# A change to a kernel

A Trainium2 kernel in raw Bass. Each change is traced through the code before it is run; then its result is given, and at the end why.

## The inputs

From the reference program:

~~~python
D_MODEL = 1024
BATCH = 1
SEQ = 256
DEPTH = 1
MEM_LEN = 256
MOBA_HEADS = 8
MOBA_HEAD_DIM = 64
MOBA_BLOCK = 256
MOBA_TOPK = 3
FOX_HEADS = 8
FOX_HEAD_DIM = 64
MEM_HEADS = 4
MEM_HEAD_DIM = 128
Q_BLOCK = 128
ROPE_THETA = 500000.0
ROPE_FRACTION_DIV = 4
N_BRANCHES = 3
D_FF = ((-((-8 * D_MODEL) // 3)) + 255) // 256 * 256
NORM_EPS = 1e-6
MOBA_WIDTH = MOBA_HEADS * MOBA_HEAD_DIM
FOX_WIDTH = FOX_HEADS * FOX_HEAD_DIM
MEM_WIDTH = MEM_HEADS * MEM_HEAD_DIM
IN_SIZES = (MOBA_WIDTH,) * 3 + (FOX_WIDTH,) * 3 + (FOX_HEADS, MEM_WIDTH) + (D_MODEL,) * N_BRANCHES
D_IN = sum(IN_SIZES)
DEPTH_2 = 2
N_MIXERS = 4
N_HEADS = 8
HEAD_DIM = D_MODEL // N_HEADS
ROPE_THETA_2 = 10000.0
HG_CHUNK = 64
DA_HALF = HEAD_DIM // 2
NSA_GROUPS = 2
NSA_HPG = N_HEADS // NSA_GROUPS
CMP_BLOCK = 32
CMP_STRIDE = 16
SLC_BLOCK = 64
SLC_TOPK = 16
WINDOW = 512
NSA_Q_BLOCK = 64
D_FF_2 = 2816
N_EXPERTS = 8
TOP_K = 2
D_FF_EXPERT = 3584
MOE_BLOCK = 128
LN_EPS = 1e-5
NEG = -1e30
FORCE = 1e9
def setup_inputs(seed=0):
    out = dict(first_inputs(seed))
    for name, value in second_inputs(seed + 1).items():
        if name != "x":
            out[name + "_2"] = value
    return out
def setup_inputs(seed=0):
    import zlib
    import numpy as np
    out = dict(_drawn_inputs(seed))
    spreads = {}
    factors = {'g_q_moba': 3.436,
     'g_k_moba': 3.294,
     'g_q_fox': 2.888,
     'g_k_fox': 3.195,
     'g_q_mem': 7.426,
     'g_k_mem': 5.38,
     'g_mem': 3.672,
     'hg_lb_2': 8.0,
     'hg_norm_g_2': 8.0,
     'da_norm_g_2': 8.0}
    for name, (base, spread) in spreads.items():
        noise = np.random.default_rng([zlib.crc32(name.encode()), seed]).standard_normal(out[name].shape)
        drawn = base * np.exp(spread * noise) if base else spread * noise
        out[name] = jnp.asarray(drawn.astype(out[name].dtype))
    for name, factor in factors.items():
        out[name] = (out[name] * factor).astype(out[name].dtype)
    return out
~~~

## The kernel

This version passes the check below. Parts that the changes do not touch are left out, as marked.

~~~python
import math
from contextlib import ExitStack
import numpy as np
import concourse.bass as bass
from concourse import mybir
F32 = mybir.dt.float32
FR = mybir.dt.float32r
U16 = mybir.dt.uint16
BF16 = mybir.dt.bfloat16
ALU = mybir.AluOpType
ACT = mybir.ActivationFunctionType
AX = mybir.AxisListType
D = 1024
S = 256
FF = 2816
FFE = 3584
NE = 8
NEG = -1e30
# ... lines 19 to 28 stand in the diff
C_RM = 384
C_RD = 448
# ... lines 31 to 38 stand in the diff
    r = np.arange(128)
    c[:, C_ID:C_ID + 128] = np.eye(128)
    c[:, C_TRIU:C_TRIU + 128] = r[:, None] <= r[None, :]
    c[:, C_CAUS:C_CAUS + 128] = np.where(r[None, :] > r[:, None], NEG, 0.0)
# ... lines 43 to 46 left out
    pos = np.arange(S, dtype=np.float32)
# ... lines 48 to 51 left out
    for t in range(2):
        a = ang[128 * t:128 * t + 128]
        c[:, C_RM + 32 * t:C_RM + 32 * t + 32] = np.concatenate([np.cos(a), np.cos(a), -np.sin(a), np.sin(a)], 1)
# ... lines 55 to 60 stand in the diff
class Stream:
    def __init__(self, e, own):
        self.e, self.own, self.n, self.seen = e, own, 0, {}
    def wait_ge(self, s, v):
        if v > 0 and self.seen.get(s.name, 0) < v:
            self.seen[s.name] = v
            self.e.wait_ge(s, v)
    def step(self, instruction):
        instruction.then_inc(self.own, 1)
        self.n += 1
        return self.own, self.n
class Banks:
# ... lines 73 to 75 left out
        self.full, self.out, self.last = {}, {}, [None] * 8
    def put(self, name, b, full=None, out=None):
        if full is None:
            self.n_full[b] += 1
            full = (self.s_full[b], self.n_full[b])
        if out is None:
            self.n_out[b] += 1
            out = (self.s_out[b], self.n_out[b])
        self.full[name], self.out[name], self.last[b] = full, out, out
        return full[0]
def build(nc, I, table, out):
    ctx = ExitStack()
    with ctx:
        def sb(name, shape, dt=F32):
            return ctx.enter_context(nc.sbuf_tensor(name, shape, dt))
        ring = sb("ring", [128, NSLOT, 4096])
        H = sb("H", [128, 2, D])
        XH = sb("XH", [128, 8, S], FR)
        XL = sb("XL", [128, 8, S], FR)
        HH, HL = (x[:, :, :].rearrange("p a n -> p (a n)").rearrange("p (t d) -> p t d", t=2) for x in (XH, XL))
        CT = sb("CT", [128, C_KEEP])
        with ExitStack() as part:
            LEVM = part.enter_context(nc.sbuf_tensor("LEVM", [128, 1024], U16))
        PO = sb("PO", [128, 2, CAP], FR)
# ... lines 100 to 107 left out
        LAMB = sb("LAMB", [128, 256])
        BFG = sb("BFG", [128, 8])
        WFG = sb("WFG", [128, 8, 8])
# ... lines 111 to 118 stand in the diff
            AR1 = part.enter_context(nc.sbuf_tensor("AR1", [128, 18 * 1024], F32))
            YH = part.enter_context(nc.sbuf_tensor("YH", [128, 4, S], FR))
            YL = part.enter_context(nc.sbuf_tensor("YL", [128, 4, S], FR))
# ... lines 122 to 124 left out
            AR3 = part.enter_context(nc.sbuf_tensor("AR3", [128, 14 * 1024 + 512], F32))
        with ExitStack() as part:
# ... lines 127 to 135 stand in the diff
                LZ = part2.enter_context(nc.sbuf_tensor("LZ", [128, 2, D], F32))
                LT = part2.enter_context(nc.sbuf_tensor("LT", [128, 4, 512], F32))
            EH = pt("EH", [128, 8, CAP], FR)
            EL = pt("EL", [128, 8, CAP], FR)
# ... lines 140 to 145 stand in the diff
            return ctx.enter_context(nc.semaphore(name))
        s_ring = [sem(f"s_ring{i}") for i in range(NSLOT + 1)]
        s_full = [sem(f"s_full{i}") for i in range(8)]
        s_out = [sem(f"s_out{i}") for i in range(8)]
        s_hi, s_lo, s_used = sem("s_hi"), sem("s_lo"), sem("s_used")
        s_colh, s_cols = sem("s_colh"), sem("s_cols")
        s_ms, s_rs, s_z, s_za = sem("s_ms"), sem("s_rs"), sem("s_z"), sem("s_za")
        s_ssq, s_ss1, s_sq = sem("s_ssq"), sem("s_ss1"), sem("s_sq")
        s_gn, s_rope = sem("s_gn"), sem("s_rope")
        s_tanh, s_mgp, s_mg = sem("s_tanh"), sem("s_mgp"), sem("s_mg")
# ... lines 156 to 162 stand in the diff
        s_gth, s_gg, s_ggp, s_osq, s_od = (sem(n) for n in ("s_gth", "s_gg", "s_ggp", "s_osq", "s_od"))
        s_lam, s_lme, s_rx, s_ru, s_mix, s_dsq, s_doo = (sem(n) for n in ("s_lam", "s_lme", "s_rx", "s_ru", "s_mix", "s_dsq", "s_doo"))
        s_hh, s_hl, s_rt, s_rte, s_mk, s_one, s_most, s_pos, s_gw = (sem(n) for n in ("s_hh", "s_hl", "s_rt", "s_rte", "s_mk", "s_one", "s_most", "s_pos", "s_gw"))
        s_po, s_eh, s_el, s_pot, s_zh, s_zl, s_add, s_h8 = (sem(n) for n in ("s_po", "s_eh", "s_el", "s_pot", "s_zh", "s_zl", "s_add", "s_h8"))
        s_pe, s_act, s_dve, s_pool = sem("s_pe"), sem("s_act"), sem("s_dve"), sem("s_pool")
        o_p2, o_mm, o_mv, o_act, o_dve = sem("o_p2"), sem("o_mm"), sem("o_mv"), sem("o_act"), sem("o_dve")
        o_w = [sem(f"o_w{i}") for i in range(3)]
        banks = Banks(s_full, s_out)
        T = {}
        ident = CT[:, C_ID:C_ID + 128]
        triu = CT[:, C_TRIU:C_TRIU + 128]
# ... lines 174 to 180 stand in the diff
        def cols(name, c0, c1):
# ... lines 182 to 189 stand in the diff
                for c in range(0, n, 512):
                    m = min(512, n - c)
                    ls += [cols(g, c, c + m), cols(u, c, c + m)] + held
                    held = [rows(d, c // 128, (c + m) // 128)]
# ... lines 194 to 204 left out
        WL_E += [cols("da_w_out_2", 0, 512), cols("da_w_out_2", 512, 1024)]
# ... lines 206 to 215 stand in the diff
        SLOT = [i % NSLOT for i in range(N_PRE)]
        for m in range(len(WL_M)):
            SLOT.append(NSLOT if m % 4 == 3 else (N_PRE + m % 4) % NSLOT)
        USE = [SLOT[0:i].count(SLOT[i]) for i in range(len(WL))]
        BEFORE = [max((j for j in range(i) if SLOT[j] == SLOT[i]), default=-1) for i in range(len(WL))]
        PIECES, PLACE, AFTER, LAST_OF = [], [], [], []
# ... lines 222 to 242 left out
        def piece(k):
            i, t0, t1 = PIECES[k]
            n = WL[i][4]
            m = (t1 - t0) * n
            b, at = PLACE[k]
            return slot(i)[:, t0 * n:t1 * n], HIS[b][:, at:at + m], LOS[b][:, at:at + m]
        def slot(i):
            return ring[:, SLOT[i], :] if SLOT[i] < NSLOT else ring4[:, :]
# ... lines 251 to 253 left out
        LEVS = AR1[:, 4096:5120]
        GATE = [ar(AR1, 2048, 2, D), ar(AR1, 0, 2, D), ar(AR1, 0, 2, D)]
        MRG = ar(AR1, 4096, 2, D)
        QT = {n: ar(AR1, 6144 + 1024 * i, 4, S) for i, n in enumerate(("qm", "km", "qf", "kf", "qc", "kc"))}
# ... lines 258 to 289 left out
        for s, at in enumerate([("km", 0), ("km", 2), ("vm", 0), ("vm", 2), ("g20", 0), ("g20", 2)]):
# ... lines 291 to 293 left out
        for s, at in enumerate([("g00", 0), ("g00", 2), ("g01", 0), ("g01", 2), ("b0", 0), ("b0", 2), ("g10", 0), ("g10", 1), ("g10", 2), ("g10", 3)]):
# ... lines 295 to 321 left out
        def pe_program(e):
            pe = Stream(e, s_pe)
            at = [0]
            def room(b):
                if banks.last[b] is not None:
                    pe.wait_ge(*banks.last[b])
            def next_piece(name, key):
                k = at[0]
                at[0] += 1
                i, t0, t1 = PIECES[k]
                assert WL[i][:2] == (name, key), (WL[i][:2], name, key)
                pe.wait_ge(s_lo, k + 1)
                _, hi, lo = piece(k)
                return hi.rearrange("p (t n) -> p t n", t=t1 - t0), lo.rearrange("p (t n) -> p t n", t=t1 - t0), (s_used, k + 1)
            def mm3(o, xh, xl, wh, wl, start, stop):
                e.matmul(o, xh, wh, start=start, stop=False)
                e.matmul(o, xh, wl, start=False, stop=False)
                return e.matmul(o, xl, wh, start=False, stop=stop)
            def turn4(b, src, name, **kw):
                for j in range(3):
                    e.transpose(PS[b][:, 128 * j:128 * j + 128], src[:, 128 * j:128 * j + 128], ident)
                e.transpose(PS[b][:, 384:512], src[:, 384:512], ident).then_inc(banks.put(name, b, **kw), 1)
# ... lines 344 to 726 left out
            for i, n in enumerate(DA_ITEMS):
                c0 = 1024 * ("q", "k", "v").index(n[1]) + 512 * int(n[2])
# ... lines 729 to 737 left out
            room(4)
            pe.wait_ge(s_one, 1)
            pe.wait_ge(s_mk, 1)
# ... lines 741 to 814 stand in the diff
                pe.wait_ge(s_zl, 2 * ex + q + 1)
                pe.wait_ge(s_pot, 2 * ex + 1)
                e.matmul(PS[b][:, :], POT[:, tt, :], ZH[:, cs], start=True, stop=False)
                e.matmul(PS[b][:, :], POT[:, tt, :], ZL[:, cs], start=False, stop=True).then_inc(banks.put(("cb", ex, k), b, out=(s_add, 4 * ex + k + 1)), 1)
            for q in range(2):
                gather(0, q)
# ... lines 821 to 848 stand in the diff
            pe = Stream(e, s_pe)
            def mm(o, l, r, a, b):
                return e.matmul(o, l, r, start=a, stop=b)
            pe.wait_ge(s_add, 4 * NE)
            for ex in range(NE):
                pe.wait_ge(o_p2, ex + 2)
# ... lines 855 to 881 left out
                for k in range(4):
                    tt, cs = k // 2, slice(512 * (k % 2), 512 * (k % 2) + 512)
                    mm(PS[k][:, :], P2T[:, tt, :], ZO[:, cs], True, True).then_inc(o_mm, 1)
                pe.wait_ge(o_mv, 9 * ex + 9)
        def act_program(e):
# ... lines 887 to 900 left out
            def piece_done():
                done[0] += 1
                split_to(done[0] + 3)
# ... lines 904 to 1105 left out
            def pieces_done(n):
                for _ in range(n):
                    piece_done()
# ... lines 1109 to 1232 left out
            for tt in range(2):
# ... lines 1234 to 1237 left out
                e.activation(HH[:, tt, :], H[:, tt, :], ACT.Copy).then_inc(s_hh, 1)
            a.wait_ge(s_rt, 1)
            for tt in range(2):
                e.activation(E2[:, tt:tt + 1], MX8[:, tt, 1:2], ACT.Exp, bias=NM8[:, tt:tt + 1])
            for tt in range(2):
                e.activation(LG8[:, tt, :], LG8[:, tt, :], ACT.Exp, bias=NM8[:, tt:tt + 1]).then_inc(s_rte, 1)
# ... lines 1244 to 1296 stand in the diff
            for tt in range(2):
# ... lines 1298 to 1314 left out
        def dve_program(e):
            v = Stream(e, s_dve)
            at = [0]
            def split_to(k):
                while at[0] <= min(k, NP - 1):
                    n = at[0]
                    at[0] += 1
                    src, hi, lo = piece(n)
# ... lines 1323 to 1325 left out
            def pieces_done(n=1):
                for _ in range(n):
                    done[0] += 1
                    split_to(done[0] + 2)
# ... lines 1330 to 1787 left out
            tri = CT[:, C_TRI8:C_TRI8 + 64].rearrange("p (a b) -> p a b", a=8)
            for tt in range(2):
                oth = LG8[:, tt, :].unsqueeze(1).to_broadcast([128, 8, 8])
                own = LG8[:, tt, :].unsqueeze(2).to_broadcast([128, 8, 8])
# ... lines 1792 to 1798 left out
            e.tensor_scalar(NM8, MX8[:, :, 0], -1.0, None, ALU.mult).then_inc(s_rt, 1)
            t = v.step(e.tensor_reduce(MK, C4, AX.X, ALU.add))
            v.wait_ge(*t)
            e.tensor_scalar(MK, MK, 2.0, None, ALU.is_lt).then_inc(s_mk, 1)
# ... lines 1803 to 1839 stand in the diff
                    v.wait_ge(*banks.full["cb", ex - 1, 3])
                e.tensor_copy(POT[:, :, :], PS[7][:, 0:256].rearrange("p (a n) -> p a n", a=2)).then_inc(s_pot, 1)
                e.tensor_copy(GS[ex], PS[7][:, 256:257]).then_inc(s_pot, 1)
            def down_out(ex):
                v.wait_ge(s_pot, 2 * ex + 2)
                for q in range(2):
# ... lines 1846 to 1852 stand in the diff
                if ex:
                    v.wait_ge(s_add, 4 * (ex - 1) + k + 1)
                e.tensor_tensor(x, x, PS[b][:, :], ALU.add).then_inc(s_add, 1)
# ... lines 1856 to 1860 left out
            v.wait_ge(s_rte, 2)
            t = v.step(e.tensor_scalar(E2, E2, 1.0, None, ALU.add))
            v.wait_ge(*t)
            t = v.step(e.reciprocal(E2, E2))
# ... lines 1865 to 1899 stand in the diff
                v.wait_ge(s_add, 4 * (NE - 1) + k + 1)
# ... lines 1901 to 1907 stand in the diff
            for tt, c in ((0, 0), (0, 1), (1, 0)):
                gain_rows(3, tt, c)
# ... lines 1910 to 1916 stand in the diff
                for tt in range(2):
                    t = e.tensor_scalar(P2[:, tt, :], iota, POS2[:, tt, ex:ex + 1], None, ALU.is_equal)
                t.then_inc(o_p2, 1)
# ... lines 1920 to 1943 left out
        def pool_program(e):
# ... lines 1945 to 2064 left out
            e.memset(ONES_M, 1.0).then_inc(s_one, 1)
# ... lines 2066 to 2068 left out
            inverse_root("ln3")
            gain_rows(3, 1, 1)
# ... lines 2071 to 2093 stand in the diff
        def sp_second(e):
            q = Stream(e, s_pe)
            q.wait_ge(s_add, 4 * NE)
            for ex in range(NE):
                for c in range(7):
                    k = 7 * ex + c
                    for i, (name, n0, n1) in enumerate((("moe_w_gate_2", 512 * c, 0), ("moe_w_up_2", 512 * c, 0), ("moe_w_down_2", 4 * c, 4))):
                        src = I[f"{name}.{ex}"].rearrange("(t p) n -> p t n", p=128)
                        src = src[:, n0:n0 + n1, :] if n1 else src[:, :, n0:n0 + 512]
                        if k:
                            x0, c0 = divmod(k - 1, 7)
# ... lines 2105 to 2119 left out
        QD, KD = ar(AR3, 0, 8, S), ar(AR3, 2048, 8, S)
# ... lines 2121 to 2153 left out
        LP, LS, LE, NL = sm(128), sm(2), sm(2), sm(1)
        DRS = [[sm(2), sm(2)] for _ in range(8)]
        DMX, DNM, DRI = ([[sm(2), sm(2)] for _ in range(4)] for _ in range(3))
        C4 = LP.rearrange("p (t a b) -> p t a b", t=2, a=8)
# ... lines 2158 to 2163 stand in the diff
        XO = LZ[:, 0, :].rearrange("p (k n) -> p k n", k=8)
        ZO = LZ[:, 1, :]
# ... lines 2166 to 2169 left out
        POS2 = HID[:, 1, 8:24].rearrange("p (a n) -> p a n", a=2)
# ... lines 2171 to 2173 left out
        def _(e):
            pe_program(e)
        @block.scalar
        def _(e):
            act_program(e)
        @block.vector
        def _(e):
            dve_program(e)
        @block.gpsimd
        def _(e):
            pool_program(e)
        @block.sync
        def _(e):
# ... lines 2187 to 2197 left out
    arrays, I = {}, {}
# ... lines 2199 to 2202 left out
        elif name in _ROWS:
# ... lines 2204 to 2208 left out
        I[name] = ap
# ... lines 2210 to 2214 left out
    table = nc.dram_tensor("in_table", c.shape, F32, kind="ExternalInput").ap()
# ... lines 2216 to 2219 left out
~~~

## The check

Each version is built for the chip and then run in the instruction-level simulator with its race detector on. The run must end, and the outputs must be finite and agree with the reference within bounds. A version can fail by a data race, a semaphore race, a deadlock, NaN or inf, wrong values, a read of memory that it has not written, or a refusal by the build. The simulator fills memory that was never written with NaN and refuses most reads of bytes that still belong to an earlier tile. The race detector takes semaphore waits and drains, with what follows from them, as order. Queue order serves between TensorE's matmuls and transposes, except in the row-tile case below; on another engine it does not order a compute instruction's write after an earlier compute instruction's read, whatever the distance. It also counts as data races, when nothing orders them, two engines on one PSUM bank and 32-partition quadrant, reads included; two matmuls from different row tiles of one tiling mode into one bank and quadrant; and two Pool instructions in which different Q7 cores both read or both write the same 16 partitions, the cores being counted from each operand's start partition. A wait on an engine's compute instruction covers its earlier compute instructions. Most reads of SBUF or PSUM bytes last written under another tensor's name are refused, padding included.

## Change 1, to the kernel above

~~~diff
--- before.py
+++ after.py
@@ -19,10 +19,13 @@
 ALPHA = 4.0 ** 0.25
 LAM_INIT = 0.8 - 0.6 * math.exp(-0.3)
 NSLOT = 3
-CH = 896
+CH = 512
 NCH = FFE // CH
 CAP = 128
 LIM = 128
+LIM_L = 64
+RANK = (0, 5, 1, 2, 6, 3, 4, 7)
+LIGHT = (1, 4, 7)
 C_ID = 0
 C_TRIU = 128
 C_CAUS = 256
@@ -31,8 +34,9 @@
 C_TRI8 = 704
 C_IOTA = 768
 C_LEV = 896
+C_LAST = 1920
 C_KEEP = C_LEV
-C_END = 1920
+C_END = 2112
 V_MIX, V_MEM, V_FFN, V_LNG, V_LNB, V_QF, V_KF, V_QC, V_KC, V_LB = 0, 8, 16, 24, 56, 88, 89, 90, 91, 92
 def constant_table():
     c = np.zeros((128, C_END), np.float32)
@@ -55,6 +59,8 @@
         a = ang2[128 * t:128 * t + 128]
         c[:, C_RD + 128 * t:C_RD + 128 * t + 128] = np.concatenate([np.cos(a), np.cos(a), -np.sin(a), np.sin(a)], 1)
     c[:, C_IOTA:C_IOTA + 128] = np.where(r < LIM, r, -999)[None, :]
+    c[:, C_LAST:C_LAST + 128] = np.where(r % 64 < LIM_L, r % 64, -999)[None, :]
+    c[:, C_LAST + 128:C_LAST + 192] = r[:, None] % 64 == np.arange(64)[None, :]
     i = np.arange(8)
     c[:, C_TRI8:C_TRI8 + 64] = (i[None, :] < i[:, None]).astype(np.float32).reshape(1, 64)
     return c
@@ -111,8 +117,9 @@
         WRT = sb("WRT", [128, 8, 8])
         W8 = [sb(f"W8{i}", [128, 8, 8], FR) for i in range(4)]
         CNT = sb("CNT", [1, 1], mybir.dt.int32)
+        EID = sb("EID", [1, 8], mybir.dt.int32)
         MH = sb("MH", [128, 8])
-        SM = sb("SM", [128, 1024])
+        SM = sb("SM", [128, 1008])
         WHB = [sb(f"WHB{i}", [128, 2048], FR) for i in range(2)]
         WLB = [sb(f"WLB{i}", [128, 2048], FR) for i in range(2)]
         with ExitStack() as part:
@@ -127,9 +134,10 @@
             def pt(name, shape, dt=F32):
                 return part.enter_context(nc.sbuf_tensor(name, shape, dt))
             HID = pt("HID", [128, 2, CH])
+            UB = pt("UB", [128, CH])
+            SGT = pt("SGT", [128, 256])
             HTH = pt("HTH", [128, 2, 512], FR)
             HTL = pt("HTL", [128, 2, 512], FR)
-            EHT, ELT = (x[:, :, :].rearrange("p a n -> p (a n)") for x in (HTH, HTL))
             WHX = [pt(f"WHX{i}", [128, 2048], FR) for i in range(2)]
             WLX = [pt(f"WLX{i}", [128, 2048], FR) for i in range(2)]
             with ExitStack() as part2:
@@ -140,6 +148,7 @@
             ZH = pt("ZH", [128, D], FR)
             ZL = pt("ZL", [128, D], FR)
             ring4 = pt("ring4", [128, 4096])
+            CT2 = pt("CT2", [128, 192])
         P8 = ctx.enter_context(nc.psum_tensor("PS", [128, 4096], F32))
         PS = [P8[:, 512 * b:512 * b + 512] for b in range(8)]
         def sem(name):
@@ -156,7 +165,8 @@
         s_nm, s_pv, s_yh = sem("s_nm"), sem("s_pv"), sem("s_yh")
         s_const, s_w8, s_sel, s_lga, s_lg, s_levm = (sem(n) for n in ("s_const", "s_w8", "s_sel", "s_lga", "s_lg", "s_levm"))
         s_tab, s_x, s_mem, s_vec, s_bc, s_ln, s_outd, s_lvt, s_pset = (sem(n) for n in ("s_tab", "s_x", "s_mem", "s_vec", "s_bc", "s_ln", "s_outd", "s_lvt", "s_pset"))
-        s_hid, s_hth, s_htl, s_sgt = sem("s_hid"), sem("s_hth"), sem("s_htl"), sem("s_sgt")
+        s_tab2 = sem("s_tab2")
+        s_hid, s_hth, s_htl, s_sgt, s_ub, s_perm = sem("s_hid"), sem("s_hth"), sem("s_htl"), sem("s_sgt"), sem("s_ub"), sem("s_perm")
         s_nb, s_tm, s_hp, s_hd = sem("s_nb"), sem("s_tm"), sem("s_hp"), sem("s_hd")
         s_lbd, s_lbe, s_sg, s_kk, s_lf, s_cc, s_q0, s_set = (sem(n) for n in ("s_lbd", "s_lbe", "s_sg", "s_kk", "s_lf", "s_cc", "s_q0", "s_set"))
         s_ed, s_ee, s_qs, s_ks, s_lv, s_stt, s_vv = (sem(n) for n in ("s_ed", "s_ee", "s_qs", "s_ks", "s_lv", "s_stt", "s_vv"))
@@ -174,7 +184,7 @@
         sm_at = [0]
         def sm(n):
             sm_at[0] += n
-            assert sm_at[0] <= 1024
+            assert sm_at[0] <= 1008
             return SM[:, sm_at[0] - n:sm_at[0]]
         def ar(area, at, a, n):
             return area[:, at:at + a * n].rearrange("p (a n) -> p a n", a=a)
@@ -182,8 +192,6 @@
             return (name, c0, I[name].rearrange("(t p) n -> p t n", p=128)[:, :, c0:c1], 8, c1 - c0)
         def rows(name, t0, t1):
             return (name, t0, I[name].rearrange("(t p) n -> p t n", p=128)[:, t0:t1, :], t1 - t0, D)
-        def half_cols(name, c0, t0):
-            return (name, (c0, t0), I[name].rearrange("(t p) n -> p t n", p=128)[:, t0:t0 + 4, c0:c0 + CH], 4, CH)
         def ffn_list(jobs, n):
             ls, held = [], []
             for g, u, d in jobs:
@@ -206,10 +214,8 @@
         WL_M, held = [], []
         for ex in range(NE):
             for c in range(NCH):
-                for name in (f"moe_w_gate_2.{ex}", f"moe_w_up_2.{ex}"):
-                    WL_M += [half_cols(name, CH * c, 0), half_cols(name, CH * c, 4)]
-                WL_M += held
-                held = [rows(f"moe_w_down_2.{ex}", 7 * c, 7 * c + 4), rows(f"moe_w_down_2.{ex}", 7 * c + 4, 7 * c + 7)]
+                WL_M += [(f"gate {ex}", CH * c, None, 8, CH), (f"up {ex}", CH * c, None, 8, CH)] + held
+                held = [(f"down {ex}", 4 * c, None, 4, D)]
         WL_M += held
         WL = WL_A + WL_F1 + WL_C + WL_F2 + WL_E + WL_M
         N_PRE = len(WL) - len(WL_M)
@@ -741,74 +747,96 @@
             e.matmul(PS[4][:, 0:8], triu, MK[:, 0, :], start=True, stop=True)
             e.matmul(PS[4][:, 8:16], ONES_M, MK[:, 0, :], start=True, stop=False)
             e.matmul(PS[4][:, 8:16], triu, MK[:, 1, :], start=False, stop=True)
-            e.matmul(PS[4][0:1, 16:24], ONES_M[:, 0:1], MK[:, 0, :], start=True, stop=False)
-            e.matmul(PS[4][0:1, 16:24], ONES_M[:, 0:1], MK[:, 1, :], start=False, stop=True).then_inc(banks.put("cnt", 4), 1)
+            e.matmul(PS[4][:, 16:24], ONES_M, MK[:, 0, :], start=True, stop=False)
+            e.matmul(PS[4][:, 16:24], ONES_M, MK[:, 1, :], start=False, stop=True).then_inc(banks.put("cnt", 4), 1)
             def gather(ex, q):
                 pe.wait_ge(s_po, ex + 1)
                 pe.wait_ge(s_hh, 2)
                 pe.wait_ge(s_hl, 2)
+                light = ex in LIGHT
                 for n, src in enumerate((HH, HL)):
-                    b = 6 + n
-                    room(b)
+                    b = 6 + (q if light else n)
+                    if not (light and n):
+                        room(b)
                     for j in range(4):
                         d = 4 * q + j
                         for tt in range(2):
-                            t = e.matmul(PS[b][:, 128 * j:128 * j + CAP], src[:, tt, 128 * d:128 * d + 128], PO[:, tt, :], start=(tt == 0), stop=(tt == 1))
-                    t.then_inc(banks.put(("ga", ex, q, n), b, out=((s_eh, s_el)[n], 2 * ex + q + 1)), 1)
-            def expert_half(kind, name, ex, c, b0):
-                for q in range(4):
-                    hi, lo, used = next_piece(name, (CH * c, 4 * (q // 2)))
-                    pe.wait_ge(s_eh, 2 * ex + q // 2 + 1)
-                    pe.wait_ge(s_el, 2 * ex + q // 2 + 1)
-                    for j in range(2):
-                        kt = 2 * q + j
-                        for s in range(2):
-                            if kt == 0:
-                                room(b0 + s)
-                            cs = slice(448 * s, 448 * s + 448)
-                            t = mm3(PS[b0 + s][:, 0:448], EH[:, kt, :], EL[:, kt, :], hi[:, j, cs], lo[:, j, cs], kt == 0, kt == 7)
+                            if light:
+                                at_ = 128 * j + 64 * n
+                                t = e.matmul(PS[b][:, at_:at_ + 64], src[:, tt, 128 * d:128 * d + 128], PO[:, tt, 0:64], start=(tt == 0), stop=(tt == 1))
+                            else:
+                                t = e.matmul(PS[b][:, 128 * j:128 * j + CAP], src[:, tt, 128 * d:128 * d + 128], PO[:, tt, :], start=(tt == 0), stop=(tt == 1))
+                    if n or not light:
+                        t.then_inc(banks.put(("ga", ex, q, n), b), 1)
+            def expert_half(kind, ex, c, b):
+                for h2 in range(2):
+                    hi, lo, used = next_piece(f"{kind} {ex}", CH * c)
+                    if ex not in LIGHT:
+                        pe.wait_ge(*banks.out["ga", ex, h2, 0])
+                    pe.wait_ge(*banks.out["ga", ex, h2, 1])
+                    if h2 == 0:
+                        room(b)
+                    for j in range(4):
+                        kt = 4 * h2 + j
+                        if ex in LIGHT:
+                            e.matmul(PS[b][:, :], EH[:, kt, :], hi[:, j, :], start=(kt == 0), stop=False)
+                            t = e.matmul(PS[b][:, :], EH[:, kt, :], lo[:, j, :], start=False, stop=(kt == 7))
+                        else:
+                            t = mm3(PS[b][:, :], EH[:, kt, :], EL[:, kt, :], hi[:, j, :], lo[:, j, :], kt == 0, kt == 7)
                     t.then_inc(used[0], 1)
-                for s in range(2):
-                    banks.put((kind, ex, c, s), b0 + s, full=used, out=(s_sgt if kind == "mg" else s_h8, NCH * ex + c + 1))
+                banks.put((kind, ex, c), b, full=used)
                 T["e read", ex] = used
             def expert_turn(ex, c):
                 n = NCH * ex + c
+                i = n % 2
                 room(6)
-                room(7)
-                pe.wait_ge(s_h8, n + 1)
-                for j in range(7):
-                    t = e.transpose(P8[:, 3072 + 128 * j:3200 + 128 * j], HID[:, n % 2, 128 * j:128 * j + 128], ident)
-                t.then_inc(banks.put(("mt", ex, c), 7, out=(s_htl, 24 + n + 1)), 1)
-                banks.put(("mt", ex, c, 6), 6, full=banks.full["mt", ex, c], out=(s_htl, 24 + n + 1))
-            def expert_down(ex, c, between=lambda: None):
-                n = NCH * ex + c
-                for q in range(4):
-                    hi, lo, used = next_piece(f"moe_w_down_2.{ex}", 7 * c + 4 * (q // 2))
-                    pe.wait_ge(s_htl, 24 + n + 1)
-                    if c == 0 and q == 0:
+                if ex in LIGHT:
+                    pe.wait_ge(s_tab2, 16)
+                    for x, (kind, src) in enumerate((("gate", HID[:, i, :]), ("up", UB[:, :]))):
+                        pe.wait_ge(*banks.out[kind, ex, c])
+                        for j in range(4):
+                            at_ = 256 * x + 64 * j
+                            t = e.matmul(PS[6][:, at_:at_ + 64], src[:, 128 * j:128 * j + 128], CT2[:, 128:192], start=True, stop=True)
+                    t.then_inc(banks.put(("mt", ex, c), 6, out=(s_htl, 24 + n + 1)), 1)
+                else:
+                    pe.wait_ge(*banks.out["up", ex, c])
+                    turn4(6, HID[:, i, :], ("mt", ex, c), out=(s_htl, 24 + n + 1))
+            def expert_down(ex, c, between):
+                i = (NCH * ex + c) % 2
+                for h2 in range(2):
+                    hi, lo, used = next_piece(f"down {ex}", 4 * c)
+                    pe.wait_ge(s_htl, 24 + NCH * ex + c + 1)
+                    if c == 0 and h2 == 0:
                         room(4)
                         room(5)
-                    for jj in range(2 if q < 3 else 1):
-                        j = 2 * q + jj
+                    for jj in range(2):
+                        j = 2 * h2 + jj
                         xs = slice(128 * j, 128 * j + 128)
-                        for s in range(2):
-                            cs = slice(512 * s, 512 * s + 512)
-                            t = mm3(PS[4 + s][:, :], EHT[:, xs], ELT[:, xs], hi[:, jj, cs], lo[:, jj, cs], c == 0 and j == 0, c == NCH - 1 and j == 6)
+                        for q in range(2):
+                            cs = slice(512 * q, 512 * q + 512)
+                            first, end = c == 0 and j == 0, c == NCH - 1 and j == 3
+                            if ex in LIGHT:
+                                e.matmul(PS[4 + q][:, :], HTH[:, i, xs], hi[:, jj, cs], start=first, stop=False)
+                                t = e.matmul(PS[4 + q][:, :], HTH[:, i, xs], lo[:, jj, cs], start=False, stop=end)
+                            else:
+                                t = mm3(PS[4 + q][:, :], HTH[:, i, xs], HTL[:, i, xs], hi[:, jj, cs], lo[:, jj, cs], first, end)
                     t.then_inc(used[0], 1)
-                    if q == 1:
+                    if h2 == 0:
                         between()
+                T["ht read", ex, c, "m"] = used
                 if c == NCH - 1:
-                    for s in range(2):
-                        banks.put(("md", ex, s), 4 + s, full=used, out=(s_zl, 2 * ex + s + 1))
+                    for q in range(2):
+                        banks.put(("md", ex, q), 4 + q, full=used, out=(s_zl, 2 * ex + q + 1))
             def scatter_lists(ex):
                 room(7)
                 pe.wait_ge(s_po, ex + 1)
-                pe.wait_ge(s_gw, 2)
+                pe.wait_ge(s_gw, 3)
                 for tt in range(2):
                     e.transpose(PS[7][:, 128 * tt:128 * tt + 128], PO[:, tt, :].bitcast(F32), ident)
-                e.matmul(PS[7][:, 256:257], PO[:, 0, :].bitcast(F32), G[:, 0, ex:ex + 1], start=True, stop=False)
-                e.matmul(PS[7][:, 256:257], PO[:, 1, :].bitcast(F32), G[:, 1, ex:ex + 1], start=False, stop=True).then_inc(banks.put(("sl", ex), 7, out=(s_pot, 2 * ex + 2)), 1)
-            def combine(ex, k, b):
+                r = RANK[ex]
+                e.matmul(PS[7][:, 256:257], PO[:, 0, :].bitcast(F32), GR[:, 0, r:r + 1], start=True, stop=False)
+                e.matmul(PS[7][:, 256:257], PO[:, 1, :].bitcast(F32), GR[:, 1, r:r + 1], start=False, stop=True).then_inc(banks.put(("sl", ex), 7, out=(s_pot, 2 * ex + 2)), 1)
+            def combine(ex, k, b=7):
                 tt, q = k // 2, k % 2
                 cs = slice(512 * q, 512 * q + 512)
                 room(b)
@@ -821,28 +849,27 @@
             before = None
             for ex in range(NE):
                 for c in range(NCH):
-                    last = c == NCH - 1
-                    expert_half("mg", f"moe_w_gate_2.{ex}", ex, c, 0)
+                    i = (NCH * ex + c) % 2
+                    more = c == NCH - 1 and ex < NE - 1
+                    expert_half("gate", ex, c, i)
                     if before is not None:
                         expert_turn(*before)
-                    if last:
-                        scatter_lists(ex)
-                    expert_half("mu", f"moe_w_up_2.{ex}", ex, c, 2)
-                    if ex and c in (1, 2):
-                        combine(ex - 1, 2 * c - 2, 7)
-                        combine(ex - 1, 2 * c - 1, 6)
-                    more = last and ex < NE - 1
+                    expert_half("up", ex, c, 2 + i)
                     if more:
                         gather(ex + 1, 0)
+                    if ex and 1 <= c <= 4:
+                        combine(ex - 1, c - 1)
+                    if c == 5:
+                        scatter_lists(ex)
                     if before is not None:
                         expert_down(*before, (lambda: gather(ex + 1, 1)) if more else (lambda: None))
                     before = ex, c
             expert_turn(*before)
-            expert_down(*before)
+            expert_down(*before, lambda: None)
             for k in range(4):
                 combine(NE - 1, k, (7, 0, 1, 2)[k])
             pe.wait_ge(s_most, 1)
-            n_most = e.value_load(CNT[0:1, 0:1], min_val=0, max_val=S)
+            n_most = e.value_load(CNT[0:1, 0:1], min_val=0, max_val=S + LIM)
             with e.If(n_most > LIM):
                 pe_second(e)
         def pe_second(e):
@@ -1244,53 +1271,85 @@
             def gathered(ex, q):
                 if ex:
                     a.wait_ge(*T["e read", ex - 1])
-                a.wait_ge(*banks.full["ga", ex, q, 0])
-                e.activation(EH[:, 4 * q:4 * q + 4, :], PS[6][:, :].rearrange("p (j n) -> p j n", j=4), ACT.Copy).then_inc(s_eh, 1)
+                n, b = (1, 6 + q) if ex in LIGHT else (0, 6)
+                a.wait_ge(*banks.full["ga", ex, q, n])
+                e.activation(EH[:, 4 * q:4 * q + 4, :], PS[b].rearrange("p (j n) -> p j n", j=4), ACT.Copy).then_inc(banks.out["ga", ex, q, n][0], 1)
             def expert_gate(ex, c):
                 n = NCH * ex + c
-                a.wait_ge(*banks.full["mg", ex, c, 1])
+                a.wait_ge(*banks.full["gate", ex, c])
                 if n >= 2:
                     a.wait_ge(*banks.full["mt", (n - 2) // NCH, (n - 2) % NCH])
-                if n < 2:
-                    a.wait_ge(s_most, 1)
-                g = P8[:, 0:1024].rearrange("p (s n) -> p s n", s=2)[:, :, 0:448]
-                e.activation(HID[:, n % 2, :].rearrange("p (s n) -> p s n", s=2), g, ACT.Silu).then_inc(s_sgt, 1)
-            def expert_turned(ex, c):
-                a.wait_ge(*banks.full["mt", ex, c])
-                e.activation(EHT[:, 0:CH], P8[:, 3072:3072 + CH], ACT.Copy).then_inc(s_hth, 1)
+                else:
+                    a.wait_ge(*banks.full["cnt"])
+                e.activation(HID[:, n % 2, :], PS[n % 2], ACT.Copy if ex in LIGHT else ACT.Silu).then_inc(banks.out["gate", ex, c][0], 1)
+            def expert_up(ex, c):
+                n = NCH * ex + c
+                if ex in LIGHT:
+                    a.wait_ge(*banks.full["up", ex, c])
+                    a.wait_ge(*banks.full["mt", (n - 1) // NCH, (n - 1) % NCH])
+                    e.activation(UB[:, :], PS[2 + n % 2], ACT.Copy).then_inc(banks.out["up", ex, c][0], 1)
+            def expert_turned(ex, c, stage):
+                n = NCH * ex + c
+                light = ex in LIGHT
+                if stage == 0 and light:
+                    a.wait_ge(*banks.full["mt", ex, c])
+                    if T["light at", n]:
+                        a.wait_ge(s_htl, 24 + T["light at", n])
+                    e.activation(SGT[:, :], PS[6][:, 0:256], ACT.Silu).then_inc(s_sgt, 1)
+                if stage == 1 or not light:
+                    if n >= 2:
+                        a.wait_ge(*T["ht read", (n - 2) // NCH, (n - 2) % NCH, "m"])
+                    if light:
+                        a.wait_ge(s_ub, T["light", n] + 1)
+                        h = HTH[:, n % 2, :].rearrange("p (j x n) -> p j x n", j=4, x=2)[:, :, 0, :]
+                        e.activation(h, SGT[:, :].rearrange("p (j n) -> p j n", j=4), ACT.Copy).then_inc(s_hth, 1)
+                    elif stage == 0:
+                        a.wait_ge(*banks.full["mt", ex, c])
+                        e.activation(HTH[:, n % 2, :], PS[6], ACT.Copy).then_inc(s_hth, 1)
             def down_out(ex):
                 for q in range(2):
                     a.wait_ge(*banks.full["md", ex, q])
                     a.wait_ge(s_pot, 2 * ex + 2)
                     if ex:
                         a.wait_ge(*banks.full["cb", ex - 1, 3])
-                    e.activation(ZH[:, 512 * q:512 * q + 512], PS[4 + q][:, :], ACT.Copy, scale=GS[ex]).then_inc(s_zh, 1)
+                    e.activation(ZH[:, 512 * q:512 * q + 512], PS[4 + q], ACT.Copy, scale=GS[ex]).then_inc(s_zh, 1)
+            k, at_ = 0, 0
+            for n in range(NCH * NE):
+                if n // NCH in LIGHT:
+                    T["light", n], T["light at", n] = k, at_
+                    k, at_ = k + 1, n + 1
             for q in range(2):
                 gathered(0, q)
             before = None
             for ex in range(NE):
                 for c in range(NCH):
-                    pieces_done(4)
+                    piece_done()
                     expert_gate(ex, c)
+                    piece_done()
                     if before is not None:
-                        expert_turned(*before)
-                    pieces_done(4)
+                        expert_turned(*before, 0)
+                    piece_done()
+                    if before is not None:
+                        expert_turned(*before, 1)
+                    piece_done()
+                    expert_up(ex, c)
                     more = c == NCH - 1 and ex < NE - 1
                     if more:
                         gathered(ex + 1, 0)
                     if before is not None:
-                        pieces_done(2)
+                        piece_done()
                         if more:
                             gathered(ex + 1, 1)
-                        pieces_done(2)
+                        piece_done()
                         if before[1] == NCH - 1:
                             down_out(before[0])
                     before = ex, c
-            expert_turned(*before)
-            pieces_done(4)
+            for stage in range(2):
+                expert_turned(*before, stage)
+            pieces_done(2)
             down_out(NE - 1)
             a.wait_ge(s_most, 1)
-            n_most = e.value_load(CNT[0:1, 0:1], min_val=0, max_val=S)
+            n_most = e.value_load(CNT[0:1, 0:1], min_val=0, max_val=S + LIM)
             with e.If(n_most > LIM):
                 act_second(e)
             norm_rows("ln3")
@@ -1803,37 +1862,92 @@
             row_lows(0)
             row_lows(1)
             v.wait_ge(*banks.full["cnt"])
-            t = v.step(e.tensor_reduce(MOST[0:1, :], PS[4][0:1, 16:24], AX.X, ALU.max))
-            v.wait_ge(*t)
-            e.tensor_copy(CNT[:, :], MOST[0:1, :]).then_inc(s_most, 1)
+            e.tensor_copy(CNT0, PS[4][:, 16:24])
+            e.tensor_copy(NCNT, PS[4][:, 16:24]).then_inc(s_one, 1)
             v.wait_ge(s_mk, 1)
             e.tensor_tensor(POS, PS[4][:, 0:16].rearrange("p (a e) -> p a e", a=2), MK, ALU.mult).then_inc(banks.out["cnt"][0], 1)
             v.wait_ge(*banks.out["cnt"])
             e.tensor_scalar(POS, POS, -1.0, None, ALU.add).then_inc(s_pos, 1)
             v.wait_ge(s_pos, 1)
-            iota = CT[:, C_IOTA:C_IOTA + CAP]
             def lists(ex):
                 if ex:
                     v.wait_ge(*banks.full["sl", ex - 1])
-                for tt in range(2):
-                    t = e.tensor_scalar(PO[:, tt, :], iota, POS[:, tt, ex:ex + 1], None, ALU.is_equal)
+                iota = CT2[:, 0:CAP] if ex in LIGHT else CT[:, C_IOTA:C_IOTA + CAP]
+                v.wait_ge(s_tab2, 16)
+                pos = POSR if ex else POS
+                for tt in range(2):
+                    t = e.tensor_scalar(PO[:, tt, :], iota, pos[:, tt, RANK[ex]:RANK[ex] + 1], None, ALU.is_equal)
                 t.then_inc(s_po, 1)
+            def order():
+                v.wait_ge(s_one, 2)
+                t = v.step(e.memset(NCNT[:, 0:1], 999.0))
+                v.wait_ge(*t)
+                oth = NCNT.unsqueeze(1).to_broadcast([128, 8, 8])
+                own = NCNT.unsqueeze(2).to_broadcast([128, 8, 8])
+                v.step(e.tensor_tensor(C4[:, 0], oth, own, ALU.is_gt))
+                t = v.step(e.tensor_tensor(C4[:, 1], oth, own, ALU.is_equal))
+                v.wait_ge(*t)
+                t = v.step(e.tensor_tensor(C4[:, 1], C4[:, 1], tri, ALU.mult))
+                v.wait_ge(*t)
+                t = v.step(e.tensor_tensor(C4[:, 0], C4[:, 0], C4[:, 1], ALU.add))
+                v.wait_ge(*t)
+                t = v.step(e.tensor_reduce(RNK, C4[:, 0], AX.X, ALU.add))
+                v.wait_ge(*t)
+                t = v.step(e.tensor_scalar(CAPV, RNK, 4.5, float(LIM - LIM_L), ALU.is_lt, ALU.mult))
+                eight = CT[:, C_IOTA:C_IOTA + 8]
+                t2 = v.step(e.tensor_tensor(C4[:, 0], RNK.unsqueeze(1).to_broadcast([128, 8, 8]), eight.unsqueeze(2).to_broadcast([128, 8, 8]), ALU.is_equal))
+                v.wait_ge(*t)
+                t = v.step(e.tensor_scalar(CAPV, CAPV, float(LIM_L), None, ALU.add))
+                v.wait_ge(*t2)
+                t2 = v.step(e.tensor_tensor(C4[:, 1], C4[:, 0], eight.unsqueeze(1).to_broadcast([128, 8, 8]), ALU.mult))
+                v.wait_ge(*t2)
+                t2 = v.step(e.tensor_reduce(MX8[:, 0, :], C4[:, 1], AX.X, ALU.add))
+                v.wait_ge(*t2)
+                e.tensor_copy(EID[:, :], MX8[0:1, 0, :]).then_inc(s_perm, 1)
+                v.wait_ge(*t)
+                v.wait_ge(s_rte, 2)
+                for src, dst in ((POS, POSR), (G, GR)):
+                    if src is G:
+                        v.wait_ge(s_gw, 2)
+                    for tt in range(2):
+                        t = v.step(e.tensor_tensor(Q4[:, tt], C4[:, 0], src[:, tt, :].unsqueeze(1).to_broadcast([128, 8, 8]), ALU.mult))
+                    v.wait_ge(*t)
+                    for tt in range(2):
+                        t = e.tensor_reduce(dst[:, tt, :], Q4[:, tt], AX.X, ALU.add)
+                    if src is G:
+                        t.then_inc(s_gw, 1)
+                    else:
+                        v.wait_ge(*v.step(t))
+                t = v.step(e.tensor_tensor(MX8[:, 1, :], CNT0, CAPV, ALU.subtract))
+                v.wait_ge(*t)
+                t = v.step(e.tensor_reduce(MOST, MX8[:, 1, :], AX.X, ALU.max))
+                v.wait_ge(*t)
+                e.tensor_scalar(CNT[:, :], MOST[0:1, :], float(LIM), None, ALU.add).then_inc(s_most, 1)
             def gathered(ex, q):
+                if ex in LIGHT:
+                    return
                 if ex:
                     v.wait_ge(*T["e read", ex - 1])
                 v.wait_ge(*banks.full["ga", ex, q, 1])
-                e.tensor_copy(EL[:, 4 * q:4 * q + 4, :], PS[7][:, :].rearrange("p (j n) -> p j n", j=4)).then_inc(s_el, 1)
+                e.tensor_copy(EL[:, 4 * q:4 * q + 4, :], PS[7].rearrange("p (j n) -> p j n", j=4)).then_inc(banks.out["ga", ex, q, 1][0], 1)
             def expert_turned(ex, c):
                 n = NCH * ex + c
+                if ex in LIGHT:
+                    k = T["light", n]
+                    v.wait_ge(s_sgt, k + 1)
+                    e.tensor_tensor(SGT[:, :], PS[6][:, 256:512], SGT[:, :], ALU.mult).then_inc(s_ub, 1)
+                    v.wait_ge(s_hth, 24 + n + 1)
+                    h = HTH[:, n % 2, :].rearrange("p (j x n) -> p j x n", j=4, x=2)
+                    e.tensor_tensor(h[:, :, 1, :], SGT[:, :].rearrange("p (j n) -> p j n", j=4), h[:, :, 0, :].bitcast(F32), ALU.subtract).then_inc(s_htl, 1)
+                    return
                 v.wait_ge(s_hth, 24 + n + 1)
-                e.tensor_tensor(ELT[:, 0:CH], P8[:, 3072:3072 + CH], EHT[:, 0:CH].bitcast(F32), ALU.subtract).then_inc(s_htl, 1)
+                e.tensor_tensor(HTL[:, n % 2, :], PS[6], HTH[:, n % 2, :].bitcast(F32), ALU.subtract).then_inc(s_htl, 1)
             def expert_up(ex, c):
                 n = NCH * ex + c
-                v.wait_ge(*banks.full["mu", ex, c, 1])
-                v.wait_ge(s_sgt, n + 1)
-                h = HID[:, n % 2, :].rearrange("p (s n) -> p s n", s=2)
-                u = P8[:, 1024:2048].rearrange("p (s n) -> p s n", s=2)[:, :, 0:448]
-                e.tensor_tensor(h, u, h, ALU.mult).then_inc(s_h8, 1)
+                if ex not in LIGHT:
+                    v.wait_ge(*banks.full["up", ex, c])
+                    v.wait_ge(*banks.out["gate", ex, c])
+                    e.tensor_tensor(HID[:, n % 2, :], PS[2 + n % 2], HID[:, n % 2, :], ALU.mult).then_inc(banks.out["up", ex, c][0], 1)
             def scatter_lists(ex):
                 v.wait_ge(*banks.full["sl", ex])
                 if ex:
@@ -1846,7 +1960,7 @@
                     v.wait_ge(s_zh, 2 * ex + q + 1)
                     e.scalar_tensor_tensor(out=ZL[:, 512 * q:512 * q + 512], in0=PS[4 + q][:, :], scalar=GS[ex], in1=ZH[:, 512 * q:512 * q + 512].bitcast(F32),
                                            op0=ALU.mult, op1=ALU.subtract).then_inc(s_zl, 1)
-            def combined(ex, k, b):
+            def combined(ex, k, b=7):
                 tt, q = k // 2, k % 2
                 x = H[:, tt, 512 * q:512 * q + 512]
                 v.wait_ge(*banks.full["cb", ex, k])
@@ -1865,35 +1979,35 @@
             v.wait_ge(*t)
             for tt in range(2):
                 e.scalar_tensor_tensor(out=G[:, tt, :], in0=LG8[:, tt, :], scalar=E2[:, tt:tt + 1], in1=MK[:, tt, :], op0=ALU.mult, op1=ALU.mult).then_inc(s_gw, 1)
+            order()
             before = None
             for ex in range(NE):
                 for c in range(NCH):
-                    last = c == NCH - 1
-                    pieces_done(4)
+                    pieces_done(2)
                     if before is not None:
                         expert_turned(*before)
-                    if last:
+                    pieces_done()
+                    expert_up(ex, c)
+                    pieces_done()
+                    more = c == NCH - 1 and ex < NE - 1
+                    if more:
+                        gathered(ex + 1, 0)
+                    if ex and 1 <= c <= 4:
+                        combined(ex - 1, c - 1)
+                    if c == 5:
                         scatter_lists(ex)
                         if ex < NE - 1:
                             lists(ex + 1)
-                    pieces_done(4)
-                    expert_up(ex, c)
-                    if ex and c in (1, 2):
-                        combined(ex - 1, 2 * c - 2, 7)
-                        combined(ex - 1, 2 * c - 1, 6)
-                    more = last and ex < NE - 1
-                    if more:
-                        gathered(ex + 1, 0)
                     if before is not None:
-                        pieces_done(2)
+                        pieces_done()
                         if more:
                             gathered(ex + 1, 1)
-                        pieces_done(2)
+                        pieces_done()
                         if before[1] == NCH - 1:
                             down_out(before[0])
                     before = ex, c
             expert_turned(*before)
-            pieces_done(4)
+            pieces_done(2)
             down_out(NE - 1)
             for k in range(4):
                 combined(NE - 1, k, (7, 0, 1, 2)[k])
@@ -1901,7 +2015,7 @@
                 v.step(e.bn_stats(LNS[3][k // 2][:, 6 * (k % 2):6 * (k % 2) + 6], H[:, k // 2, 512 * (k % 2):512 * (k % 2) + 512]))
             v.wait_ge(s_dve, v.n)
             v.wait_ge(s_most, 1)
-            n_most = e.value_load(CNT[0:1, 0:1], min_val=0, max_val=S)
+            n_most = e.value_load(CNT[0:1, 0:1], min_val=0, max_val=S + LIM)
             with e.If(n_most > LIM):
                 dve_second(e)
             norm_rows(3)
@@ -1910,7 +2024,7 @@
         def dve_second(e):
             v = Stream(e, s_dve)
             iota = CT[:, C_IOTA:C_IOTA + CAP]
-            e.tensor_scalar(POS2, POS, float(-LIM), None, ALU.add).then_inc(o_p2, 1)
+            e.tensor_tensor(POS2, POS, CAPV.unsqueeze(1).to_broadcast([128, 2, 8]), ALU.subtract).then_inc(o_p2, 1)
             v.wait_ge(o_p2, 1)
             for ex in range(NE):
                 v.wait_ge(o_mm, 33 * ex)
@@ -2071,23 +2185,36 @@
             p.wait_ge(s_outd, 32)
         def sp_program(e):
             q = Stream(e, s_pe)
+            def source(i):
+                if WL[i][2] is not None:
+                    return WL[i][2]
+                kind, ex = WL[i][0].split()
+                ex, at_ = int(ex), WL[i][1]
+                w = I[f"moe_w_{kind}_2"]
+                if ex and (kind, at_) == ("gate", 0):
+                    q.wait_ge(s_perm, 1)
+                    T["expert", ex] = e.value_load(EID[0:1, RANK[ex]:RANK[ex] + 1], min_val=0, max_val=NE - 1)
+                w = w[bass.ds(T["expert", ex], 1)] if ex else w[0:1]
+                w = w.rearrange("o (t p) n -> p (o t) n", p=128)
+                return w[:, at_:at_ + 4, :] if kind == "down" else w[:, :, at_:at_ + CH]
             def load(i):
                 t, n = WL[i][3:]
                 if BEFORE[i] >= 0:
                     q.wait_ge(s_lo, LAST_OF[BEFORE[i]] + 1)
                 elif SLOT[i] == NSLOT:
                     q.wait_ge(s_used, FIRST["E"])
-                e.dma_start(slot(i)[:, 0:t * n].rearrange("p (t n) -> p t n", t=t), WL[i][2]).then_inc(s_ring[SLOT[i]], 16)
+                    e.dma_start(CT2[:, :], table[:, C_LAST:C_END]).then_inc(s_tab2, 16)
+                e.dma_start(slot(i)[:, 0:t * n].rearrange("p (t n) -> p t n", t=t), source(i)).then_inc(s_ring[SLOT[i]], 16)
             load(0)
             e.dma_start(H[:, :, :], I["x"].rearrange("(a p) n -> p a n", p=128)).then_inc(s_x, 16)
             load(1)
             load(2)
-            e.dma_start(LEVS, table[:, C_KEEP:C_END]).then_inc(s_lvt, 16)
+            e.dma_start(LEVS, table[:, C_KEEP:C_LAST]).then_inc(s_lvt, 16)
             for i in range(NSLOT, len(WL)):
                 load(i)
             q.wait_ge(s_most, 1)
             q.wait_ge(s_lo, NP)
-            n_most = e.value_load(CNT[0:1, 0:1], min_val=0, max_val=S)
+            n_most = e.value_load(CNT[0:1, 0:1], min_val=0, max_val=S + LIM)
             with e.If(n_most > LIM):
                 sp_second(e)
             q.wait_ge(s_outd, 32)
@@ -2158,6 +2285,8 @@
         Q4 = VS[:, 0:128].rearrange("p (t a b) -> p t a b", t=2, a=8)
         LG8, MX8, G, MK, POS = (sm(16).rearrange("p (a e) -> p a e", a=2) for _ in range(5))
         NM8, E2, MOST = sm(2), sm(2), sm(1)
+        NCNT, CNT0, RNK, CAPV = sm(8), sm(8), sm(8), sm(8)
+        POSR, GR = (sm(16).rearrange("p (a e) -> p a e", a=2) for _ in range(2))
         GS = [sm(1) for _ in range(NE)]
         WARM = sm(8)
         ONES_M = HID[:, 0, 0:128]
~~~

### Trace

1. Hunks in order.
   - Constants: CH 896→512 (NCH = 7), RANK, LIGHT, and a table tail at columns 1920..2111.
   - Allocation: EID, SM at 1008, HID [128,2,512], UB, SGT, CT2; EHT and ELT go.
   - Semaphores: s_tab2, s_ub, s_perm.
   - WL_M: whole gate and up loads plus a down load.
   - PE: the count goes to all rows; gather, expert_half, turn, down, lists and combine are rewritten.
   - ACT: gathered, gate, up, turned in two stages.
   - DVE: CNT0, NCNT, `order()`, lists, light turned.
   - dve_second: POS2 subtracts CAPV.
   - SP: register-indexed source and CT2 load.
   - SM: NCNT, CNT0, RNK, CAPV, POSR, GR.

2. Space. HID was 7168 B per partition; HID 4096 + UB 2048 + SGT 1024 = 7168, so HTH keeps its place. CT2 adds 768 B, EID a padded 32 B or so, and SM gives back 64 B. The printed tensors come to about 199.7 KB against about 208 KiB, but several allocation lines are left out, so the total cannot be formed. Whether SM's 64 new columns fit under `assert sm_at[0] <= 1008` is also unseen.

3. Is CT2 written over live bytes? Its DMA sits in the `elif SLOT[i] == NSLOT` branch, behind `q.wait_ge(s_used, FIRST["E"])`, exactly once. By the printed sizes, AR3 (59,392 B) ends before ring4, and CT2 follows ring4. The earlier AR1 area is the only overlap, and ring4's load after the same wait already reuses it.

4. Does `lists(0)`, which waits s_tab2, deadlock? SP reaches load N_PRE+3 after loads N_PRE..+2, which need s_lo of the last three E loads. DVE made those before the router, since PE consumed those pieces to get H. No cycle.

5. s_one now has two incrementers, Pool's memset and DVE's NCNT copy. PE waits 1, and DVE's increment follows full["cnt"], which follows that wait. Only Pool can meet it. DVE's wait for 2 needs both. Closed.

6. `order()` by values. NCNT[0]=999 puts expert 0 at rank 0. `own` varies on a, `oth` on b, tri[a,b] = b<a, so RNK[a] is a unique rank. CAPV = 64·(rank<4.5)+64: ranks 0..4 get 128, ranks 5..7 get 64. RANK maps ex 1, 4, 7 to ranks 5, 6, 7, matching LIGHT. C4[:,0] becomes [r][e] = (RNK[e]==r); multiplied by e and summed it gives EID.

7. Hazards within it. C4[:,0] is rewritten after the RNK reduce was waited; C4[:,1] after the add was waited; CAPV in place after `v.wait_ge(*t)`. Q4 is rewritten for G after `v.wait_ge(*v.step(t))` on the POSR reduces. MX8[:,0] and MX8[:,1] were read by ACT's E2 and DVE's NM8; both precede s_rte≥2. The CNT0 copy lies before NCNT's increment, and a wait covers earlier instructions. GR's last reduce brings s_gw to 3, which PE waits.

8. CNT = max(count−cap)+128, at most 256−64+128 = 320 ≤ 384; above 128 calls the second pass. POS2 = POS−CAPV, unselected −1 stays negative. Expert indexing agrees on both sides.

9. SP source. `s_perm` is awaited at gate c=0 of ex≥1 (m=20), while `order()` precedes the DVE expert loop and needs no piece of that load. Down of ex 0 chunk 6 comes after gate 1 but uses `T["expert", ex]` by its own ex, or `w[0:1]`. That `I["moe_w_gate_2"]` exists rests on `I[name] = ap`; the lines around it are left out.

10. Gather, light. Bank 6+q, columns 128j+64n: HH in 0..63, HL in 64..127 of each block. Both fill one bank after one `room(b)`, each group closed before the next start. The Trainium skill, on PSUM, states that a first matmul clears bits and not data, so finished groups survive. ACT alone evacuates, incrementing out of ("ga",ex,q,1); EH writes wait `T["e read", ex - 1]`. EL is not read for light experts.

11. s_out[7] is incremented by DVE for heavy experts and by ACT for light q=1. Is that a semaphore race? Every use of bank 7 passes `room(7)` on the last out, so increments are serialised. The same holds for s_out[2] and s_out[3] between DVE and ACT.

12. Light arithmetic. Gate rows 0..63 hold hi·W, rows 64..127 lo·W. The fold CT2[:,128:192] (r%64==col) sums them while transposing: lhsT [128,128], rhs [128,64], output [128,64] at 256x+64j, 512 columns, one bank. Silu of the first half and product with the second gives h. HTH blocks hold hi then lo; down output rows split likewise. PO has duplicated columns from CT2[:,0:128], so combine adds both halves and GS scales both. The result is correct.

13. Light handshakes at ex=1, n=7 (k=0) then n=8 (k=1). ACT writes SGT after mt and, for n=8, s_htl≥24+8, DVE's last SGT read for n=7. DVE waits s_sgt k+1, multiplies in place, increments s_ub; ACT waits s_ub k+1, writes HTH hi, increments s_hth to 24+n+1; DVE subtracts and increments s_htl. At ex=4, n=28, `T["light at"]` is 14, the n=13 chunk. ACT and DVE touch bank 6 in sequence through s_sgt. HTH reuse waits "ht read" n−2; DVE inherits it through s_hth.

14. HID and UB. ACT's HID write waits full mt n−2; n=0,1 wait full["cnt"], PE's last ONES_M read. UB waits mt n−1. Heavy DVE waits the gate's out, and PE waits the up's out. Closed.

15. Deadlock in pieces. One trip: gate 0,1; up 2,3; down 4,5. With four buffers of 2048, ACT's third piece_done splits piece 6 into piece 2's buffer. PE reaches up h0 after turn(before), needing no stage 1 from ACT, so ACT proceeds. The fifth needs piece 4: PE down h0 needs s_htl, and stage 1 came earlier. Then for a heavy ex+1 gather(ex+1,1) needs rooms released by gathered(ex+1,0), before the fifth on both engines. First trip without down: 4 done; last: 2. Counts agree.

16. Bank 7 through one expert: combine c=1..4, scatter_lists c=5, gather c=6. Each is released by s_add, s_pot or ga out from DVE code at the same c. lists(ex+1) waits full["sl",ex] before rewriting PO. POT waits cb(ex−1,3). Banks 4 and 5 wait s_zl, raised at c=0 before down at c=1. Final combines use 7,0,1,2 behind room.

17. Weighing. No certain fault was found. The riskiest new access is the in-place SGT product shared by ACT and DVE, closed by `a.wait_ge(s_htl, 24 + T["light at", n])` and `a.wait_ge(s_ub, T["light", n] + 1)`. Remaining risk lies in the unseen space and SM totals and in hidden HID aliases. The forecast is a pass.

Verdict before the run: it passes the check (chance of passing: 77 in 100).

### Result

The version passed the check. It also gave the right result on a Trainium2 chip.

## Why change 1 passed

A near version deadlocked:

~~~text
DeadlockException: Deadlock detected!
simulate(): machine quiescent with 9 timeline(s) still parked — deadlock:
  Core 0: PE waits for ACT, ACT waits for PE.
  The program has branches, so an instruction said to be still to come may never run.
  Core 0: PE is stuck at I-5511 (EventSemaphore, just before kernel.py:348): s_out6 (Sem118) is 30 and must be >= 31. ACT I-13699 (Activation, kernel.py:1275) would add 1, but comes 48 instructions after I-13620, where ACT is stuck; 10 more instructions would add to it.
[cut]
~~~

From that version to this one:

~~~diff
--- before.py
+++ after.py
@@ -788,17 +788,18 @@
                 T["e read", ex] = used
             def expert_turn(ex, c):
-                i = (NCH * ex + c) % 2
+                n = NCH * ex + c
+                i = n % 2
                 room(6)
                 if ex in LIGHT:
                     pe.wait_ge(s_tab2, 16)
-                    for n, (kind, src) in enumerate((("gate", HID[:, i, :]), ("up", UB[:, :]))):
+                    for x, (kind, src) in enumerate((("gate", HID[:, i, :]), ("up", UB[:, :]))):
                         pe.wait_ge(*banks.out[kind, ex, c])
                         for j in range(4):
-                            at_ = 256 * n + 64 * j
+                            at_ = 256 * x + 64 * j
                             t = e.matmul(PS[6][:, at_:at_ + 64], src[:, 128 * j:128 * j + 128], CT2[:, 128:192], start=True, stop=True)
-                    t.then_inc(banks.put(("mt", ex, c), 6), 1)
+                    t.then_inc(banks.put(("mt", ex, c), 6, out=(s_htl, 24 + n + 1)), 1)
                 else:
                     pe.wait_ge(*banks.out["up", ex, c])
-                    turn4(6, HID[:, i, :], ("mt", ex, c))
+                    turn4(6, HID[:, i, :], ("mt", ex, c), out=(s_htl, 24 + n + 1))
             def expert_down(ex, c, between):
                 i = (NCH * ex + c) % 2
~~~

Bank 6 is where the rewrite could most easily have hung. `room(b)` waits for whatever `banks.last[b]` holds. With no `out`, `Banks.put` adds one to `n_out[6]` and expects an increment of `s_out[6]`. The consumers of a turned chunk never give one. ACT increments `s_hth` (and `s_sgt` for a light expert), and DVE ends with `.then_inc(s_htl, 1)`.

The near version's `put` for `("mt", ex, c)` had no `out`. Its message shows PE at `s_out6` 30, needing 31. The increment named is ACT's I-13699, 48 instructions past the point where ACT itself waits for PE. It is likely a later gather's copy, and the PE wait is likely the `room(6)` of the second `expert_turn`.

The passing version records `out=(s_htl, 24 + n + 1)`. Both branches of DVE's `expert_turned` raise `s_htl` once per chunk, after the last read of bank 6. The DVE instruction that raises it waits for `s_hth` first, so ACT's read is covered too. Renaming the inner index to `x` keeps `n` as the chunk number in the light branch.

The rule comes from the code: the semaphore and value recorded for a bank must be ones that its consumer really increments. The message confirms it.

The trace in hindsight. No single step decided the case. Step 13 has DVE increment `s_htl` for a light chunk, but no step ties that to `room(6)`. Step 16 follows banks 7, 4 and 5, and step 15 passes "after turn(before)" without testing that room, so the place where the near version hung was not closed.

Step 3 is false in "The earlier AR1 area is the only overlap". AR1 is 73,728 B. YH and YL, 4,096 B each, follow it in the same block and also reach the ring4 region (about 64.5 to 80.9 KB by printed sizes), while AR1 ends short of CT2. By those sizes CT2 lies at 80,896 to 81,664 B, under YL (77,824 to 81,920 B), and the step never checks YL's last use.

Step 16 is false in saying that every release of bank 7 comes "from DVE code". For a light expert's q=1 gather ACT gives the increment, as step 11 says.

Steps 2, 4, 9 and 15 leaned on left-out lines (space, E loads, `I`, piece placement). The pass settles those doubts for this build.

To carry over. When a rewrite changes which semaphore a PSUM bank's consumer increments, match each recorded `out` pair with the instruction that raises that semaphore to that value before the next wait for the bank.
